# A change to a kernel

A Trainium2 kernel in Tile for eight cores. Each change is traced through the code before it is run; then its result is given, and at the end why.

## The inputs

From the reference program:

~~~python
D_MODEL = 1024
BATCH = 1
SEQ = 1024
DEPTH = 1
HEAD_DIM = 64
DIFF_HEADS = 4
DIFF_VDIM = 2 * HEAD_DIM
DIFF_QK_WIDTH = DIFF_HEADS * 2 * HEAD_DIM
DIFF_WIDTH = DIFF_HEADS * DIFF_VDIM
NA_HEADS = 8
NA_WIDTH = NA_HEADS * HEAD_DIM
MIX_WIDTH = DIFF_WIDTH + NA_WIDTH
IN_COLS = 2 * DIFF_QK_WIDTH + DIFF_WIDTH + 3 * NA_WIDTH
GRID_W = 64
NA_ROWS = 8
NA_COLS = 16
MEM_TOKENS = 256
MEM_HEADS = 4
MEM_HEAD_DIM = 64
MEM_WIDTH = MEM_HEADS * MEM_HEAD_DIM
N_EXPERTS = 32
TOP_K = 4
D_FF = 1024
SWIGLU_LIMIT = 7.0
SWIGLU_ALPHA = 1.702
Q_BLOCK = 128
MOE_BLOCK = 128
RMS_EPS = 1e-5
kernel_name = "hybrid_diffattn_natten_moe_encoder"
_drawn_inputs = setup_float32
def setup_float32(seed: int = 0) -> dict:
    key = jax.random.key(0)
    ks = jax.random.split(key, 24)
    L = DEPTH
    nrm = lambda k, shape, s: jax.random.normal(k, shape, jnp.float32) * s
    gain = lambda k, shape: 1.0 + nrm(k, shape, 0.05)
    return {
        "x": nrm(ks[0], (BATCH, SEQ, D_MODEL), 1.0),
        "mem": nrm(ks[1], (BATCH, MEM_TOKENS, D_MODEL), 1.0),
        "norm_mix_g": gain(ks[2], (L, D_MODEL)),
        "w_in": nrm(ks[3], (L, D_MODEL, IN_COLS), D_MODEL ** -0.5),
        "lambda_q1": nrm(ks[4], (L, HEAD_DIM), 0.1),
        "lambda_k1": nrm(ks[5], (L, HEAD_DIM), 0.1),
        "lambda_q2": nrm(ks[6], (L, HEAD_DIM), 0.1),
        "lambda_k2": nrm(ks[7], (L, HEAD_DIM), 0.1),
        "subln_g": gain(ks[8], (L, DIFF_VDIM)),
        "rpb": nrm(ks[9], (L, NA_HEADS, 2 * NA_ROWS - 1, 2 * NA_COLS - 1), 0.1),
        "w_out": nrm(ks[10], (L, MIX_WIDTH, D_MODEL), MIX_WIDTH ** -0.5),
        "norm_mem_q_g": gain(ks[11], (L, D_MODEL)),
        "norm_mem_kv_g": gain(ks[12], (L, D_MODEL)),
        "w_mq": nrm(ks[13], (L, D_MODEL, MEM_WIDTH), D_MODEL ** -0.5),
        "w_mkv": nrm(ks[14], (L, D_MODEL, 2 * MEM_WIDTH), D_MODEL ** -0.5),
        "w_mo": nrm(ks[15], (L, MEM_WIDTH, D_MODEL), MEM_WIDTH ** -0.5),
        "norm_ffn_g": gain(ks[16], (L, D_MODEL)),
        "w_router": nrm(ks[17], (L, D_MODEL, N_EXPERTS), D_MODEL ** -0.5),
        "b_router": nrm(ks[18], (L, N_EXPERTS), 0.01),
        "w1": nrm(ks[19], (L, N_EXPERTS, D_MODEL, 2 * D_FF), D_MODEL ** -0.5),
        "b1": nrm(ks[20], (L, N_EXPERTS, 2 * D_FF), 0.01),
        "w2": nrm(ks[21], (L, N_EXPERTS, D_FF, D_MODEL), D_FF ** -0.5),
        "b2": nrm(ks[22], (L, N_EXPERTS, D_MODEL), 0.01),
        "norm_final_g": gain(ks[23], (D_MODEL,)),
    }
def setup_float32(seed=0):
    import zlib
    import numpy as np
    out = dict(_drawn_inputs(seed))
    spreads = {}
    factors = {'norm_mem_q_g': 2.988,
     'norm_mem_kv_g': 2.774,
     'b1': 23.273,
     'b2': 26.735,
     'b_router': 3.725}
    for name, (base, spread) in spreads.items():
        noise = np.random.default_rng([zlib.crc32(name.encode()), seed]).standard_normal(out[name].shape)
        drawn = base * np.exp(spread * noise) if base else spread * noise
        out[name] = __import__('jax').numpy.asarray(drawn.astype(out[name].dtype))
    for name, factor in factors.items():
        out[name] = (out[name] * factor).astype(out[name].dtype)
    return out
def setup_inputs():
    return {k: jnp.asarray(v).astype(jnp.bfloat16) for k, v in setup_float32(0).items()}
~~~

## The kernel

This version passes the check below. Parts that the changes do not touch are left out, as marked.

~~~python
from contextlib import ExitStack
import numpy as np
import ml_dtypes
from concourse import mybir, bass
from concourse.libnrt import PhysicalAddress, get_dma_mask_from_physical, logical_to_physical_core_id
F32 = mybir.dt.float32
BF = mybir.dt.bfloat16
HF = mybir.dt.float16
U32 = mybir.dt.uint32
ALU = mybir.AluOpType
ACT = mybir.ActivationFunctionType
AX = mybir.AxisListType
PSUM = bass.MemoryType.PSUM
DRAM = bass.MemoryType.DRAM
NEG = -1e30
GROUPS = [list(range(8))]
CAP = 256
HUGE = 1e30
TINY = 1e-20
EPS = 1e-5
TAKEN, NOTHING = -(2.0 ** 127), -(2.0 ** 126)
ARMS = 128 if all(logical_to_physical_core_id(i, 0, trn_type="TRN2") == logical_to_physical_core_id(i, 1, trn_type="TRN2") for i in range(128)) else 512
ORDER = mybir.DependencyInfo(mybir.DependencyClass.NoSync, mybir.DependencyReason.DATA)
SYNC = mybir.DependencyInfo(mybir.DependencyClass.Sync, mybir.DependencyReason.DATA)
LN8 = -2.0794415416798357
def input_shard_spec():
    e = ("core_a", "core_b", "hbm")
    return {
        "w1": (None, e, None, None),
        "b1": (None, e, None),
        "w2": (None, e, None, None),
        "b2": (None, e, None),
        "rpb": (None, e, None, None),
    }
def _consts():
    bf = ml_dtypes.bfloat16
    p = np.arange(128)
    ident = np.eye(128)
    strict = (p[:, None] < p[None, :]).astype(np.float32)
    ones = np.ones((128, 128))
    iota = np.broadcast_to(np.arange(1, CAP + 1), (128, CAP))
    qc = p % 64
    cs = np.clip(qc - 8, 0, 48)
    kc = np.arange(64)
    colmask = np.where((kc[None] >= cs[:, None]) & (kc[None] < cs[:, None] + 16), 0.0, NEG)
    cb = np.concatenate([strict, ones, iota, colmask], 1).astype(bf)
    tv = np.zeros((128, 8, 4, 3))
    tv[..., 0] = p[:, None, None] + 128 * np.arange(8)[None, :, None]
    tv[..., 2] = 1
    tv = tv.reshape(128, 96).astype(np.float16)
    cf = np.concatenate([ident, np.broadcast_to(np.arange(32), (128, 32)), 1024 + p[:, None], 1152 + p[:, None]], 1)
    pos = np.arange(1024)
    hi, lo = (pos // 128) * 128, pos % 128
    one = np.ones(1024)
    qrow = np.stack([np.stack([hi, lo, one, one]), -np.stack([hi, lo, one, one])]).astype(np.float16)
    krow, tri = [], []
    for h in range(4):
        s = 2.0 ** (-2 * (h + 1))
        krow.append(s * np.stack([one, one, -hi, -lo]))
        tri.append(-2 * s * np.maximum(p[:, None] - p[None, :], 0))
    return ident.astype(bf), cb, tv, cf.astype(np.float32), qrow, np.stack(krow).astype(np.float16), np.stack(tri).astype(bf)
def kernel(tc, ins, outs):
    nc = tc.nc
    PE, DV, SC, GP, SY = nc.tensor, nc.vector, nc.scalar, nc.gpsimd, nc.sync
    id_np, cb_np, tv_np, cf_np, qrow_np, krow_np, tri_np = _consts()
    id_d, cb_d, tv_d, cf_d, qrow_d, krow_d, tri_d = [nc.inline_tensor(a, name=f"const{i}") for i, a in enumerate((id_np, cb_np, tv_np, cf_np, qrow_np, krow_np, tri_np))]
    pid = nc.partition_id()
    hd = pid // 2
    ds = bass.ds
    with ExitStack() as es:
        dram = es.enter_context(tc.tile_pool(name="dram", bufs=1, space=DRAM))
        per = es.enter_context(tc.sbuf_pool(name="per", bufs=1))
        wp = es.enter_context(tc.sbuf_pool(name="wp", bufs=2))
        ps = es.enter_context(tc.psum_pool(name="ps", bufs=2))
        def psS(name):
            return ps.tile([128, 1024], F32, name=name, tag="S", bufs=2)
        def psB(name):
            return ps.tile([128, 512], F32, name=name, tag="b", bufs=4)
        def psT(name, dt=HF):
            return ps.tile([128, 1024], dt, name=name, tag="b", bufs=4)
        def warm(n, after=None, rows=None):
            pw = psB("warm")
            for i in range(n):
                mm = PE.matmul(pw[:], ident[:], cb[:, 0:512] if rows is None else rows, start=True, stop=True, skip_group_check=True)
                if after is not None:
                    tc.add_manual_dep(mm.ins, after.ins.name, ORDER, reason="not earlier")
        ident = per.tile([128, 128], BF, name="ident")
        idh = per.tile([128, 128], HF, name="idh")
        cb = per.tile([128, cb_np.shape[1]], BF, name="cb")
        tvb = per.tile([128, 96], HF, name="tvb")
        cf = per.tile([128, cf_np.shape[1]], F32, name="cf")
        strict = cb[:, 0:128]
        ones = cb[:, 128:256]
        iota = cb[:, 256:256 + CAP]
        colmask = cb[:, 256 + CAP:320 + CAP]
        iota32 = cf[:, 128:160]
        kst = per.tile([128, 2], F32, name="kst")
        x2 = per.tile([128, 1024], F32, name="x2")
        cols = per.tile([128, 121], F32, name="cols")
        gt = per.tile([128, 8, 4], F32, name="gt")
        partial = [dram.tile([1024 + CAP, 512], BF, name=f"partial{i}") for i in range(2)]
        hf_all = dram.tile([1024, 1024], HF, name="hf_all")
        rpd = dram.tile([64 * 1920], BF, name="rpd")
        pa_es = ExitStack()
        pa = pa_es.enter_context(tc.sbuf_pool(name="pa", bufs=1, reuse_waits="tile"))
        P = pa.tile([128, 8, 1024], BF, name="P")
        rows = pa.tile([121, 128], BF, name="rows")
        xown = pa.tile([128, 1024], BF, name="xown")
        win = pa.tile([128, 8, 448], BF, name="win", tag="W")
        rps = pa.tile([64, 15, 31], BF, name="rps")
        qall = pa.tile([128, 3, 1024], HF, name="qall", tag="Q")
        kall = pa.tile([128, 2, 1024], HF, name="kall", tag="K")
        qU, qL, qn = qall[:, 0, :], qall[:, 1, :], qall[:, 2, :]
        kT, kn = kall[:, 0, :], kall[:, 1, :]
        tri = pa.tile([128, 128], BF, name="tri")
        xnT = pa.tile([128, 8, 8, 128], HF, name="xnT", tag="B")
        v2 = pa.tile([128, 8, 256], HF, name="v2")
        o_recv = pa.tile([128, 8, 192], HF, name="o_recv")
        cc_es = ExitStack()
        cc = cc_es.enter_context(tc.collective(replica_groups=GROUPS, shared_outs=[xnT[:], v2[:], o_recv[:]], sems=4))
        def vec(t, r0, name, n):
            SY.dma_start(out=t[r0:r0 + n, :], in_=ins[name][0, :].rearrange("(k p) -> k p", p=128))
        SY.dma_start(out=xown[:], in_=ins["x"][0, ds(pid * 128, 128), :])
        SY.dma_start(out=ident[:], in_=id_d[:, :])
        vec(rows, 96, "norm_mix_g", 8)
        SY.dma_start(out=rps[:].rearrange("p a b -> p (a b)"), in_=ins["rpb"][0, 0, :, :].rearrange("a b -> (a b)").partition_broadcast(64))
        wi = ins["w_in"][0, :, :].rearrange("(k p) c -> p k c", p=128)
        for c0, n, off in ((0, 64, pid * 64), (64, 64, pid * 64 + 1536), (128, 64, pid * 64 + 512), (192, 64, pid * 64 + 2048)):
            SY.dma_start(out=win[:, :, c0:c0 + n], in_=wi[:, :, ds(off, n)])
        SC.preload_act_table_set("natural_log_exp_and_others")
        GP.memset(kst[:, 0:1], EPS)
        GP.memset(kst[:, 1:2], LN8)
        DV.tensor_copy(idh[:], ident[:])
        for t_ in (qall, kall):
            GP.memset(t_[64:128, :, :], 0.0)
        def act_table(name, after):
            pre = SC.preload_act_table_set(name)
            tc.add_manual_dep(pre.ins, after.ins.name, SYNC, reason="the table is loaded here, not earlier")
        def rsqrt(pool, ss, name, w, bias=None):
            ln = pool.tile([128, w], F32, name=name + "l")
            rr = pool.tile([128, w], F32, name=name)
            SC.activation(ln[:], ss, ACT.Ln, bias=kst[:, 0:1])
            if bias is None:
                SC.activation(rr[:], ln[:], ACT.Exp, scale=-0.5)
            else:
                SC.activation(rr[:], ln[:], ACT.Exp, scale=-0.5, bias=bias)
            return rr
        def colrows(lo, hi, src_lo, name):
            pc = ps.tile([128, 128], BF, name=name, tag="b", bufs=4)
            PE.transpose(pc[:, 0:hi - lo], rows[lo:hi, :], ident[src_lo:src_lo + hi - lo, src_lo:src_lo + hi - lo])
            DV.tensor_copy(cols[:, lo:hi], pc[:, 0:hi - lo])
        colrows(96, 104, 96, "pc0")
        gmix = lambda d: cols[:, 96 + d:97 + d]
        gkv = lambda d: cols[:, 104 + d:105 + d]
        gmq = lambda d: cols[:, 112 + d:113 + d]
        scol = cols[:, 120:121]
        junk = pa.tile([128, 1024], BF, name="junk")
        xss = pa.tile([128, 1], F32, name="xss")
        SC.activation(junk[:], xown[:], ACT.Square, scale=1.0 / 32, accum_out=xss[:])
        xrr = rsqrt(pa, xss[:], "xrr", 1)
        xdg = pa.tile([128, 128], HF, name="xdg")
        DV.tensor_scalar(xdg[:], idh[:], xrr[:], None, ALU.mult)
        xs = pa.tile([128, 8, 128], HF, name="xs", tag="Pn", bufs=2)
        pts = [psB(f"pxs{b}") for b in range(2)]
        part = lambda d: pts[d // 2 % 2][:, 256 * (d // 4) + 128 * (d % 2):256 * (d // 4) + 128 * (d % 2) + 128]
        for d in range(8):
            mm = PE.matmul(part(d), xown[:, 128 * d:128 * d + 128], xdg[:], start=True, stop=True, skip_group_check=True)
        warm(11, mm, xown[:, 0:512])
        for d in range(8):
            if d // 2 % 2:
                xs_last = SC.activation(xs[:, d, :], part(d), ACT.Copy, scale=gmix(d))
            else:
                DV.tensor_scalar(xs[:, d, :], part(d), gmix(d), None, ALU.mult)
        for half, sem in ((slice(0, 4), cc.sems[0]), (slice(4, 8), cc.sems[3])):
            inc = cc.remote_dma_broadcast_einops(xnT[:, :, half, :].rearrange("p r d t -> p r (d t)"), xs[:, half, :].rearrange("p d t -> p (d t)"), remote_sem=sem, repeat="R p f -> S p R f")
            cc.wait_inc(sem, inc, acquire=[xnT[:, :, half, :]])
        def later(out, in_):
            d = SY.dma_start(out=out, in_=in_)
            tc.add_manual_dep(d.ins, xs_last.ins.name, SYNC, reason="the tokens go first")
        def vec_later(t, r0, name, n):
            later(t[r0:r0 + n, :], ins[name][0, :].rearrange("(k p) -> k p", p=128))
        later(win[:, :, 256:384], wi[:, :, ds(hd * 128 + 1024, 128)])
        later(win[:, :, 384:448], wi[:, :, ds(pid * 64 + 2560, 64)])
        later(cb[:], cb_d[:, :])
        later(qU[64:68, :], qrow_d[0, :, :])
        later(qL[64:68, :], qrow_d[1, :, :])
        later(kT[64:68, :], krow_d[ds(hd, 1), :, :].rearrange("o a b -> (o a) b"))
        later(tri[:], tri_d[ds(hd, 1), :, :].rearrange("o a b -> (o a) b"))
        later(rows[0:64, :], ins["b1"][0, :, :].rearrange("e (k p) -> (e k) p", p=128))
        later(rows[64:96, :], ins["b2"][0, :, :].rearrange("e (k p) -> (e k) p", p=128))
        vec_later(rows, 104, "norm_mem_kv_g", 8)
        vec_later(rows, 112, "norm_mem_q_g", 8)
        vec_later(rows, 120, "subln_g", 1)
        rp = pa.tile([64, 15, 128], BF, name="rp", tag="C")
        BB = pa.tile([128, 16, 64], BF, name="BB")
        BI = pa.tile([128, 10, 64], BF, name="BI")
        zt = pa.tile([128, 512], BF, name="zt")
        GP.memset(rp[:], 0.0)
        GP.memset(zt[:], 0.0)
        GP.memset(BB[:], 0.0)
        GP.tensor_copy(rp[:, :, 48:79], rps[:])
        SY.dma_start(out=rpd[:].rearrange("(q j) -> q j", q=64), in_=rp[:].rearrange("p a b -> p (a b)"))
        sk = rpd[63:63 + 64 * 1919].rearrange("(q j) -> q j", j=1919)
        for half in range(2):
            b = BB[64 * half:64 * half + 64]
            SY.dma_start(out=b[:, half:half + 14, :], in_=sk[:, 0:1792].rearrange("q (a c) -> q a c", c=128)[:, :, 0:64])
            SY.dma_start(out=b[:, half + 14, :], in_=sk[:, 1792:1856])
        wmq = pa.tile([128, 8, 256], BF, name="wmq")
        later(wmq[:], ins["w_mq"][0, :, :].rearrange("(k p) f -> p k f", p=128))
        wsh = pa.tile([128, 2, 1024], BF, name="wsh", tag="D")
        SY.dma_start(out=wsh[:, 0, :], in_=ins["w_out"][0, ds(pid * 128, 128), :])
        lmb = pa.tile([128, 4, 64], BF, name="lmb")
        for i, n in enumerate(("lambda_q1", "lambda_q2", "lambda_k1", "lambda_k2")):
            SY.dma_start(out=lmb[:, i, :], in_=ins[n][0, :].partition_broadcast(128))
        wkv = pa.tile([128, 8, 512], BF, name="wkv", tag="C")
        SY.dma_start(out=wkv[:], in_=ins["w_mkv"][0, :, :].rearrange("(k p) f -> p k f", p=128))
        mem = pa.tile([128, 2, 1024], BF, name="mem")
        SY.dma_start(out=mem[:], in_=ins["mem"][0, :, :].rearrange("(k p) f -> p k f", p=128))
        wr = pa.tile([128, 8, 32], BF, name="wr")
        SY.dma_start(out=wr[:], in_=ins["w_router"][0, :, :].rearrange("(k p) f -> p k f", p=128))
        brb = pa.tile([128, 32], BF, name="brb")
        lg = pa.tile([128, 36], F32, name="lg")
        lr = pa.tile([128, 36], F32, name="lr")
        top = pa.tile([128, 8], F32, name="top")
        DV.memset(lg[:, 32:36], NOTHING)
        SY.dma_start(out=brb[:], in_=ins["b_router"][0, :].partition_broadcast(128))
        SY.dma_start(out=cf[:], in_=cf_d[:, :])
        SY.dma_start(out=tvb[:], in_=tv_d[:, :])
        paced = []
        def pace(out, in_, after=None):
            d = SY.dma_start(out=out, in_=in_)
            if len(paced) >= 2:
                tc.add_manual_dep(d.ins, paced[-2].name, SYNC, reason="at most two weight loads in flight")
            if after is not None:
                tc.add_manual_dep(d.ins, after.ins.name, SYNC, reason="the exchange goes first")
            paced.append(d.ins)
        def w1load(e, w1, after=()):
            for c in range(8):
                pace(w1[:, c, :], ins["w1"][0, e, 128 * c:128 * (c + 1), :], after[c] if c < len(after) else None)
            return w1
        def w2load(e, w2, after=None):
            for c in range(4):
                pace(w2[:, 2 * c:2 * c + 2, :], ins["w2"][0, e, 256 * c:256 * (c + 1), :].rearrange("(k p) f -> p k f", p=128), after if c < 2 else None)
            return w2
        def zero(i, r):
            pace(partial[i][r:r + 512, :].rearrange("(a p) f -> p a f", p=128), zt[:].unsqueeze(1).to_broadcast([128, 4, 512]))
        W1, W2 = {}, {}
        W1[0] = w1load(0, wp.tile([128, 8, 2048], BF, name="w1_0", tag="w1", bufs=2))
        wout = pa.tile([128, 8, 1024], BF, name="wout", tag="B")
        for c in range(4):
            pace(wout[:, 2 * c:2 * c + 2, :], ins["w_out"][0, 256 * c:256 * c + 256, :].rearrange("(k p) f -> p k f", p=128))
        W1[1] = w1load(1, wp.tile([128, 8, 2048], BF, name="w1_1", tag="w1", bufs=2))
        gff = pa.tile([128, 1024], BF, name="gff")
        SY.dma_start(out=gff[:], in_=ins["norm_ffn_g"][0, :].partition_broadcast(128))
        wmo = pa.tile([128, 2, 1024], BF, name="wmo", tag="K")
        vd = pa.tile([128, 8, 129], HF, name="vd")
        vn = pa.tile([128, 8, 65], HF, name="vn")
        GP.memset(vd[:, :, 128], 1.0)
        GP.memset(vn[:, :, 64], 1.0)
        def na_bias(t):
            if t == 0:
                return BB, 7, 0, 4
            if t == 1:
                return BB, 5, 0, 4
            if t < 6:
                return BI, 0, t - 2, 5
            return (BB, 3, 4, 4) if t == 6 else (BB, 1, 4, 4)
        pkq = {}
        for k0 in (0, 4):
            for h in range(2):
                sl = slice(512 * h, 512 * h + 512)
                for n, c0 in (("k", 128), ("q", 0)):
                    if k0 == 0:
                        pkq[n, h] = psB(f"p{n}{h}")
                    for k in range(k0, k0 + 4):
                        PE.matmul(pkq[n, h][:], win[:, k, c0:c0 + 128], xnT[:, 4 * h:4 * h + 4, k, :], start=k == 0, stop=k == 7)
                if k0:
                    pk, pq = pkq["k", h], pkq["q", h]
                    DV.tensor_copy(kT[0:64, sl], pk[0:64, :])
                    last_kn = DV.tensor_copy(kn[0:64, sl], pk[64:128, :])
                    SC.activation(qU[0:64, sl], pq[0:64, :], ACT.Copy, scale=0.125)
                    SC.activation(qn[0:64, sl], pq[64:128, :], ACT.Copy, scale=0.125)
                    GP.tensor_copy(qL[0:64, sl], qU[0:64, sl])
        def values(t):
            pv = psB(f"pv{t}")
            for j in range(2):
                for k in range(8):
                    PE.matmul(pv[:, 256 * j:256 * j + 192], xnT[:, t + j, k, :], win[:, k, 256:448], start=k == 0, stop=k == 7, skip_group_check=True)
            pvv = pv[:].rearrange("p (j c) -> p j c", j=2)
            DV.tensor_copy(vd[:, t:t + 2, 0:128], pvv[:, :, 0:128])
            return DV.tensor_copy(vn[:, t:t + 2, 0:64], pvv[:, :, 128:192])
        def scores(kt):
            ks = slice(128 * kt, 128 * kt + 128)
            s_ = psS(f"st{kt}")
            for lo, hi, q in ((0, 128 * kt + 128, qU), (128 * kt + 128, 1024, qL)):
                for b0 in (0, 512):
                    a, z = max(lo, b0), min(hi, b0 + 512)
                    if a < z:
                        PE.matmul(s_[:, a:z], kT[:, ks], q[:, a:z], start=True, stop=True, skip_group_check=True)
                    if q is qU and a <= 128 * kt < z:
                        PE.matmul(s_[:, ks], tri[:], ident[:], start=False, stop=True, skip_group_check=True)
            SC.activation(P[:, kt, :], s_[:], ACT.Exp)
        for kt in range(8):
# ... lines 304 to 307 left out
        tc.add_manual_dep(bb.ins, last_v.ins.name, ORDER, reason="keys and values go first")
# ... lines 309 to 312 left out
        lpr = pa.tile([128, 2, 64], F32, name="lpr")
        lam = pa.tile([128, 4], F32, name="lam")
        lp = DV.tensor_tensor(lpr[:], lmb[:, 0:2, :], lmb[:, 2:4, :], ALU.mult)
        tc.add_manual_dep(lp.ins, last_v.ins.name, ORDER, reason="keys and values go first")
# ... lines 317 to 322 left out
        pc = ps.tile([128, 128], BF, name="pc2", tag="b", bufs=4)
        PE.transpose(pc[:, 0:25], rows[96:121, :], ident[96:121, 96:121])
        DV.tensor_copy(cols[:, 104:121], pc[:, 8:25])
        b1v = cols[:, 0:64].rearrange("p (e h f) -> p e h f", e=4, h=2)[:, :, 1, :]
# ... lines 327 to 331 left out
        for d in range(8):
            PE.transpose(pt[:, 128 * d:128 * d + 128], wsh[:, 0, 128 * d:128 * d + 128], ident[:])
        DV.tensor_copy(wsh[:, 1, :], pt[:])
        pv2 = psB("pv2")
        for k in range(8):
            PE.matmul(pv2[:, 0:256], wsh[:, 1, 128 * k:128 * k + 128], wmqg[:, k, :], start=k == 0, stop=k == 7)
        v2s = pa.tile([128, 256], HF, name="v2s")
# ... lines 339 to 341 left out
        xoT = pa.tile([128, 1024], BF, name="xoT")
        pt = psT("pxoT", BF)
        for d in range(8):
            PE.transpose(pt[:, 128 * d:128 * d + 128], xown[:, 128 * d:128 * d + 128], ident[:])
        DV.tensor_copy(xoT[:], pt[:])
        o_send = pa.tile([128, 8, 192], HF, name="o_send")
        rec = pa.tile([128, 16], F32, name="rec")
        def na_tile(t):
# ... lines 350 to 353 left out
            for j in range(nk):
                c = slice(128 * j, 128 * j + 128)
                PE.matmul(n_[:, c], kn[:, (k0 + j) * 128:(k0 + j + 1) * 128], qn[:, qs], start=True, stop=False, skip_group_check=True)
                PE.matmul(n_[:, c], bfl[:, s0 * 64 + 128 * j:s0 * 64 + 128 * j + 128], ident[:], start=False, stop=True, skip_group_check=True)
            Pn = pa.tile([128, 640], BF, name="Pn", tag="Pn", bufs=2)
            SC.activation(Pn[:, 0:nk * 128], n_[:, 0:nk * 128], ACT.Exp)
# ... lines 360 to 373 left out
        mjunk = pa.tile([128, 1024], BF, name="mjunk", tag="xs2")
        mss = pa.tile([128, 2], F32, name="mss")
        for m in range(2):
            st = DV.scalar_tensor_tensor(mjunk[:], mem[:, m, :], 1.0 / 1024, mem[:, m, :], ALU.mult, ALU.mult, accum_out=mss[:, m:m + 1])
            tc.add_manual_dep(st.ins, done[3].ins.name, ORDER, reason="the memory may come late")
        mr = rsqrt(pa, mss[:], "mr", 2)
        mdg = pa.tile([128, 2, 128], HF, name="mdg")
        for m in range(2):
            DV.tensor_scalar(mdg[:, m, :], idh[:], mr[:, m:m + 1], None, ALU.mult)
        okc = pa.tile([128, 4], F32, name="okc")
        okb = pa.tile([128, 1], BF, name="okb")
        oki = pa.tile([128, 1], U32, name="oki")
# ... lines 386 to 393 left out
        qx = pa.tile([128, 256], F32, name="qx")
        pqx = psB("pqx")
        for g in range(2):
            for k in range(8):
                PE.matmul(pqx[:, 128 * g:128 * g + 128], wmqg[:, k, 128 * g:128 * g + 128], xoT[:, 128 * k:128 * k + 128], start=k == 0, stop=k == 7, skip_group_check=True)
        SC.copy(qx[:], pqx[:, 0:256])
        memT = pa.tile([128, 8, 256], HF, name="memT", tag="W")
        for d in range(0, 8, 2):
            pt = psB(f"pmt{d}")
            for j in range(2):
                for m in range(2):
                    PE.matmul(pt[:, 256 * j + 128 * m:256 * j + 128 * m + 128], mem[:, m, 128 * (d + j):128 * (d + j) + 128], mdg[:, m, :], start=True, stop=True, skip_group_check=True)
            for j in range(2):
                SC.activation(memT[:, d + j, :], pt[:, 256 * j:256 * j + 256], ACT.Copy, scale=gkv(d + j))
        mkT = pa.tile([128, 2, 256], HF, name="mkT")
        mv = pa.tile([128, 2, 256], HF, name="mv")
# ... lines 410 to 420 left out
        with tc.If(okv < 128):
            sm = pa.tile([128, 4], F32, name="sm")
            PT = pa.tile([128, 8, 128], BF, name="PT", tag="xs2")
            def safe_rows(s_, n, v, w, dst):
# ... lines 425 to 428 left out
                for j in range(n):
                    PE.transpose(pt[:, 128 * j:128 * j + 128], junk[:, 128 * j:128 * j + 128], ident[:])
                DV.tensor_copy(PT[:, 0:n, :].rearrange("p a b -> p (a b)"), pt[:, 0:128 * n])
                po = psB("posafe")
# ... lines 433 to 436 left out
            for t in range(8):
                qs = slice(128 * t, 128 * t + 128)
                s_ = psS("ssafe")
                for kt in range(8):
                    ks = slice(128 * kt, 128 * kt + 128)
                    PE.matmul(s_[:, ks], (qU if kt >= t else qL)[:, qs], kT[:, ks], start=True, stop=kt != t, skip_group_check=True)
                    if kt == t:
                        PE.matmul(s_[:, ks], ident[:], tri[:], start=False, stop=True, skip_group_check=True)
                safe_rows(s_, 8, lambda j: vd[:, j, :], 128, o_send[:, t, 0:128])
                bt, s0, k0, nk = na_bias(t)
                bfl = bt[:].rearrange("p a b -> p (a b)")
                s_ = psS("nsafe")
                for j in range(nk):
                    c = slice(128 * j, 128 * j + 128)
                    PE.matmul(s_[:, c], qn[:, qs], kn[:, (k0 + j) * 128:(k0 + j + 1) * 128], start=True, stop=False, skip_group_check=True)
                    PE.matmul(s_[:, c], ident[:], bfl[:, s0 * 64 + 128 * j:s0 * 64 + 128 * j + 128], start=False, stop=True, skip_group_check=True)
                safe_rows(s_, nk, lambda j: vn[:, k0 + j, :], 64, o_send[:, t, 128:192])
        inc = cc.remote_dma_broadcast_einops(o_recv[:], o_send[:], remote_sem=cc.sems[2], rearrange="R p S c -> S p R c")
# ... lines 455 to 458 left out
        late = pa.tile([128, 4, 1024], HF, name="late", tag="C")
        mixT, Pm, PmT, hfT = [late[:, i, :] for i in range(4)]
        hfb = pa.tile([128, 1024], HF, name="hfb")[:]
        postq = pa.tile([128, 3, 4, 128], HF, name="postq")
        od, dgo = postq[:, 0, :, :], postq[:, 1, :, :]
        mna = postq[:, 2, :, :].rearrange("p a b -> p (a b)")
        oss = pa.tile([128, 4], F32, name="oss")
        orv = o_recv[:].rearrange("p (h c) f -> p h c f", c=2)
        GP.tensor_copy(mna.rearrange("p (h f) -> p h f", h=8), o_recv[:, :, 128:192])
        for h in range(4):
            first = DV.scalar_tensor_tensor(od[:, h, :], orv[:, h, 1, 0:128], nlam, orv[:, h, 0, 0:128], ALU.mult, ALU.add)
            SC.activation(junk[:, 0:128], od[:, h, :], ACT.Square, scale=128.0 ** -0.5, accum_out=oss[:, h:h + 1])
            if h == 0:
                pace(wmo[:, 0, :], ins["w_mo"][0, 0:128, :], first)
                pace(wmo[:, 1, :], ins["w_mo"][0, 128:256, :], first)
                W2[0] = w2load(0, wp.tile([128, 8, 1024], BF, name="w2_0", tag="w2", bufs=1))
# ... lines 475 to 480 left out
        for b in range(2):
            PE.matmul(px[:, 512 * b:512 * b + 512], ident[:], xown[:, 512 * b:512 * b + 512], start=True, stop=False, skip_group_check=True)
        warm(6)
        pnt = psB("pnt")
        for j in range(4):
            PE.matmul(pnt[:, 128 * j:128 * j + 128], mna[:, 128 * j:128 * j + 128], idh[:], start=True, stop=True, skip_group_check=True)
        SC.copy(mixT[:, 512:1024], pnt[:])
        pdt = psB("pdt")
        for h in range(4):
            PE.matmul(pdt[:, 128 * h:128 * h + 128], od[:, h, :], dgo[:, h, :], start=True, stop=True, skip_group_check=True)
        DV.tensor_scalar(mixT[:, 0:512], pdt[:], scol, None, ALU.mult)
        korder = (4, 5, 6, 7, 0, 1, 2, 3)
        pq = psB("pqm")
        for ks_ in (korder[:4], korder[4:]):
            for k in ks_:
                for g in range(2):
                    PE.matmul(pq[:, 128 * g:128 * g + 128], v2[:, k, 128 * g:128 * g + 128], mixT[:, 128 * k:128 * k + 128], start=(k == 4 and g == 0), stop=k == 3, skip_group_check=True)
            for b in range(2):
                for k in ks_:
                    PE.matmul(px[:, 512 * b:512 * b + 512], mixT[:, 128 * k:128 * k + 128], wout[:, k, 512 * b:512 * b + 512], start=False, stop=False, skip_group_check=True)
        qm = pa.tile([128, 2, 128], HF, name="qm")
        DV.tensor_tensor(qm[:].rearrange("p g t -> p (g t)"), pq[:, 0:256], qx[:], ALU.add)
        pS = psS("pS")
        for h in range(4):
            o = 64 * (h % 2)
            sl_ = (h % 2) * 2 + h // 2
            PE.matmul(pS[:, 256 * sl_:256 * sl_ + 256], qm[o:o + 64, h // 2, :], mkT[o:o + 64, h // 2, :], start=True, stop=True, skip_group_check=True)
        mx = pa.tile([128, 4], F32, name="mx")
        msum = pa.tile([128, 4], F32, name="msum")
        nb = pa.tile([128, 4], F32, name="nb")
        xs1 = pa.tile([128, 3], F32, name="xs1")
# ... lines 512 to 520 left out
        def transpose8(src, dst, name):
            for b, cp in enumerate((DV.tensor_copy, SC.copy)):
                pt = psT(f"{name}{b}")
                for d in range(4):
                    PE.transpose(pt[:, 128 * d:128 * d + 128], src[:, 512 * b + 128 * d:512 * b + 128 * d + 128], idh[:])
                cp(dst[:, 512 * b:512 * b + 512], pt[:, 0:512])
        transpose8(Pm, PmT, "pPmT")
        pom = psB("pom")
        for h in range(4):
# ... lines 530 to 532 left out
            for m in range(2):
                PE.matmul(pom[o:o + 64, 128 * g:128 * g + 128], mv[:, m, 64 * h:64 * h + 64], PmT[:, 256 * sl_ + 128 * m:256 * sl_ + 128 * m + 128], start=m == 0, stop=m == 1, skip_group_check=True)
        omT = pa.tile([128, 2, 128], HF, name="omT")
        DV.tensor_copy(omT[:].rearrange("p g t -> p (g t)"), pom[:, 0:256])
        for b in range(2):
            for k in range(2):
                PE.matmul(px[:, 512 * b:512 * b + 512], omT[:, k, :], wmo[:, k, 512 * b:512 * b + 512], start=False, stop=k == 1, skip_group_check=True)
        xg_ = pa.tile([128, 1024], F32, name="xg_")
        for b in range(2):
# ... lines 542 to 550 left out
        def tokens(b):
            c = slice(512 * b, 512 * b + 512)
            inc = cc.remote_dma_broadcast_einops(hf_all[:, c].rearrange("(r p) f -> r p f", p=128), hfb[:, c], remote_sem=cc.sems[2 * b], repeat="R p f -> S R p f")
            cc.wait_inc(cc.sems[2 * b], inc, acquire=[hf_all[:, c]])
# ... lines 555 to 560 left out
        nv = pa.tile([128, 3], F32, name="nv")
        ge = pa.tile([128, 32], F32, name="ge")
        gs = pa.tile([128, 8, 4], F32, name="gs")
# ... lines 564 to 577 left out
        tc.add_manual_dep(cx.ins, last_exp.ins.name, SYNC, reason="the router goes first")
# ... lines 579 to 583 left out
        mask = pm.tile([128, 32], BF, name="mask")
        gated = DV.tensor_scalar(mask[:], gtf, 0.0, None, ALU.is_gt)
        W2[1] = w2_1 = pm.tile([128, 8, 1024], BF, name="w2_1")
        W1[2] = w1_2 = pm.tile([128, 8, 2048], BF, name="w1_2")
        yT = [pm.tile([128, 8, CAP], BF, name=f"yT{i}") for i in range(2)]
        W2[2] = w2_2 = pm.tile([128, 8, 1024], BF, name="w2_2")
        tv = pm.tile([128, 8, 4, 3], HF, name="tv")
        DV.tensor_copy(tv[:].rearrange("p a b c -> p (a b c)"), tvb[:])
        DV.tensor_copy(tv[:].rearrange("p a b c -> p (a b) c")[:, :, 1], gtf)
        pp = psB("pp")
        PE.matmul(pp[:, 0:32], strict, mask[:], start=True, stop=False, skip_group_check=True)
        for d in range(1, 8):
            PE.matmul(pp[:, 4 * d:32], ones, mask[:, 0:32 - 4 * d], start=False, stop=d == 7, skip_group_check=True)
        pos = pm.tile([128, 32], F32, name="pos")
        DV.scalar_tensor_tensor(pos[:], pp[:, 0:32], 1.0, mask[:], ALU.add, ALU.mult)
# ... lines 599 to 601 left out
        most = pm.tile([128, 1], U32, name="most")
        DV.reduce_max(most[:], pn[:, 0:4], AX.X)
        cnt = pm.tile([128, 4], U32, name="cnt")
        DV.tensor_scalar(cnt[:], pn[:, 0:4], 1.0, float(CAP), ALU.max, ALU.min)
        gfin = pm.tile([128, 1024], BF, name="gfin")
        gact = [pm.tile([128, 8, CAP], BF, name=f"ga{i}") for i in range(2)]
        scr = [[pm.tile([128, CAP], BF, name=f"sc{i}{j}") for i in range(3)] for j in range(2)]
        for t_ in scr[0] + scr[1]:
            GP.memset(t_[:], 0.0)
        ST = CAP // 128
        OHs, xTs, infs, ixs, regs, xgs = {}, {}, {}, {}, {}, {}
        def sized(ap, reg):
            return ap if reg is None else ap.shape_from_register(reg)
        pcol = lambda e, t: pos[:, 4 * t + e:4 * t + e + 1]
        tcol = lambda e, t: tv[:, t, e, :]
        bias = {e: [cols[:, 16 * e:16 * e + 16], cols[:, 64 + 8 * e:72 + 8 * e]] for e in range(4)}
        def onehot(e, ts, pcol=pcol):
            if e not in OHs:
                OHs[e] = pm.tile([128, 8, CAP], BF, name=f"OH{e}", tag="OH", bufs=2)
            for t in ts:
                made = DV.tensor_scalar(OHs[e][:, t, :], iota, pcol(e, t), None, ALU.is_equal)
            return made
        def counts(e):
            regs[e] = []
            for eng in (PE, DV, SC):
                v = eng.value_load(cnt[0:1, e:e + 1], min_val=1, max_val=CAP)
                rg = eng.shape_register(e)
                eng.move_shape([rg], [[(1, v)]])
                regs[e].append(rg)
        def slots(e, tcol=tcol):
            OH = OHs[e]
            pi = psB(f"pi{e}")
            for t in range(8):
                for s in range(ST):
                    PE.matmul(pi[:, 4 * s:4 * s + 3], OH[:, t, 128 * s:128 * s + 128], tcol(e, t), start=t == 0 and s == 0, stop=t == 7, skip_group_check=True)
            inf = pm.tile([128, ST, 3], F32, name=f"inf{e}", tag="inf", bufs=4)
            fx = pm.tile([128, ST], F32, name=f"fx{e}", tag="fx", bufs=4)
            ix = pm.tile([128, ST], U32, name=f"ix{e}", tag="ix", bufs=4)
# ... lines 640 to 644 left out
            tx = pm.tile([128, ST], U32, name=f"tx{e}", tag="tx", bufs=4)
            DV.tensor_copy(tx[:], inf[:, :, 0])
            xgs[e] = []
            for s in range(ST):
                xg = pm.tile([128, 1024], HF, name=f"xg{e}{s}", tag=f"xg{s}{e == 4}", bufs=1 if e == 4 else 2)
# ... lines 650 to 652 left out
        def gather(e):
            xT = pm.tile([128, 8, CAP], BF, name=f"xT{e}", tag="xT", bufs=2)
            last_copy[0] = None
            for s, xg in enumerate(xgs[e]):
                cuts = (0, 4, 8) if e == 0 and s else (0, 8)
                for i, (lo, hi) in enumerate(zip(cuts, cuts[1:])):
                    pt = psT(f"pxT{e}{s}{i}")
                    for d in range(lo, hi):
                        PE.transpose(pt[:, 128 * (d - lo):128 * (d - lo) + 128], xg[:, 128 * d:128 * d + 128], idh[:])
                    c = (SC.copy if s % 2 and i == len(cuts) - 2 else DV.tensor_copy)(xT[:, lo:hi, 128 * s:128 * s + 128], pt[:, 0:128 * (hi - lo)].rearrange("p (d t) -> p d t", t=128))
                    last_copy[0] = last_copy[0] or c
            xTs[e] = xT
        def glu(ph, out, bg, bl, tmp, rD, rA):
            g_, s_, l_ = tmp
            DV.tensor_scalar(sized(g_[:], rD), sized(ph[:, 0:CAP], rD), bg, 7.0, ALU.add, ALU.min)
            SC.activation(sized(s_[:], rA), sized(g_[:], rA), ACT.Silu, scale=1.702)
            DV.tensor_scalar(sized(l_[:], rD), sized(ph[:, 256:256 + CAP], rD), bl, 8.0, ALU.add, ALU.min)
            DV.scalar_tensor_tensor(out, l_[:], -6.0, s_[:], ALU.max, ALU.mult)
        def stage1(e, fs=range(8)):
            w1, xT, act = W1[e], xTs[e], gact[e % 2]
            rP, rD, rA = regs[e]
            b1 = bias[e][0]
            for f in fs:
                ph = psB(f"ph{e}{f}")
                for half in range(2):
                    o = sized(ph[:, 256 * half:256 * half + CAP], rP)
                    for k in range(8):
                        PE.matmul(o, w1[:, k, 1024 * half + 128 * f:1024 * half + 128 * f + 128], sized(xT[:, k, :], rP), start=k == 0, stop=k == 7, skip_group_check=True)
                glu(ph, act[:, f, :], b1[:, f:f + 1], b1[:, 8 + f:9 + f], scr[f % 2], rD, rA)
        last_act, last_copy = [None], [None]
        scat = [[], []]
        def rows_out(e, hb, y, chain=True):
            inf, ix = infs[e], ixs[e]
            new = []
            for s in range(ST):
                pt = psT(f"pyr{e}{s}{hb}", BF)
                for d in range(4):
                    PE.transpose(pt[:, 128 * d:128 * d + 128], y[:, 4 * hb + d, 128 * s:128 * s + 128], ident[:])
                yr = pm.tile([128, 512], BF, name=f"yr{e}{s}{hb}", tag="yr", bufs=4)
                DV.tensor_scalar(yr[:], pt[:, 0:512], inf[:, s, 1:2], None, ALU.mult)
                sc = GP.indirect_dma_start(out=partial[hb][:, :], out_offset=bass.IndirectOffsetOnAxis(ap=ix[:, s:s + 1], axis=0), in_=yr[:], in_offset=None, compute_op=ALU.add)
                for same in new if chain else ():
                    tc.declare_no_dep(sc.ins, same.ins, reason="the slots of one expert are different tokens")
                for prev in scat[hb] if chain else ():
                    tc.add_manual_dep(sc.ins, prev.ins.name, SYNC, reason="the same token may be in both")
                new.append(sc)
            scat[hb] = new
        def stage2(e, after_half=lambda hb: None):
# ... lines 701 to 703 left out
            for hb in range(2):
                for d in range(4 * hb, 4 * hb + 4):
                    py = psB(f"py{e}{d}")
                    o = sized(py[:, 0:CAP], rP)
                    for k in range(8):
                        PE.matmul(o, w2[:, k, 128 * d:128 * d + 128], sized(act[:, k, :], rP), start=k == 0, stop=k == 7, skip_group_check=True)
                    last_act[0] = SC.activation(sized(y[:, d, :], rA), sized(py[:, 0:CAP], rA), ACT.Identity, bias=b2[:, d:d + 1], scale=1.0 / 1.702)
                rows_out(e, hb, y)
                after_half(hb)
# ... lines 713 to 717 left out
        with tc.If(mostv > CAP):
            NP = 1024 // CAP - 1
            posx = pm.tile([128, NP, 4, 8], F32, name="posx")
            for p in range(NP):
                DV.tensor_scalar(posx[:, p], pos[:].rearrange("p (t e) -> p e t", e=4), float(-CAP * (p + 1)), None, ALU.add)
            posf = posx[:].rearrange("p a e t -> p (a e t)")
            tvf = tv[:].rearrange("p t e c -> p t (e c)")
            px8 = pm.tile([128, 8], F32, name="px8")
            tvx = pm.tile([128, 8, 3], HF, name="tvx")
            bx = pm.tile([128, 24], F32, name="bx")
            bf = pm.tile([128, 3], F32, name="bf")
            W1[4], W2[4] = w1_2, w2_1
            with tc.For_i(0, 4 * NP) as i:
# ... lines 731 to 742 left out
                with tc.For_i(0, 8) as f:
# ... lines 744 to 746 left out
                    for half in range(2):
                        for k in range(8):
                            PE.matmul(ph[:, 256 * half:256 * half + CAP], w1[:, k, ds(f * 128 + 1024 * half, 128)], xT[:, k, :], start=k == 0, stop=k == 7, skip_group_check=True)
                    glu(ph, act[:, ds(f, 1), :].rearrange("p o t -> p (o t)"), bf[:, 0:1], bf[:, 1:2], scr[0], None, None)
                with tc.For_i(0, 8) as d:
                    DV.tensor_copy(bf[:, 2:3], bx[:, ds(d + 16, 1)])
                    py = psB("py4")
                    for k in range(8):
                        PE.matmul(py[:, 0:CAP], w2[:, k, ds(d * 128, 128)], act[:, k, :], start=k == 0, stop=k == 7, skip_group_check=True)
                    SC.activation(y[:, ds(d, 1), :].rearrange("p o t -> p (o t)"), py[:, 0:CAP], ACT.Identity, bias=bf[:, 2:3], scale=1.0 / 1.702)
                for hb in range(2):
                    rows_out(4, hb, y, chain=False)
# ... lines 759 to 764 left out
        cnt2 = pm.tile([128, 4], U32, name="cnt2")
        later = DV.tensor_copy(cnt2[:], cnt[:])
        tc.add_manual_dep(later.ins, last_copy[0].ins.name, SYNC, reason="no register loads ahead of the branch")
        cnt = cnt2
        counts(1)
        def front(e, nxt, mid=None):
            ahead = e + 2 if e + 2 < 4 else None
            for f in range(4):
                stage1(e, [f])
                if ahead is not None:
                    if f < 3:
                        onehot(ahead, range(3 * f, min(8, 3 * f + 3)))
                    else:
                        slots(ahead)
            if ahead is not None:
                counts(ahead)
            if mid is not None:
                stage2(mid)
            last = 7 if e else 6
            stage1(e, range(4, last))
            if nxt is not None:
                gather(nxt)
            stage1(e, range(last, 8))
        front(0, 1)
        W1[3] = w1load(3, wp.tile([128, 8, 2048], BF, name="w1_3", tag="w1", bufs=2))
        w2load(2, w2_2)
        front(1, 2, 0)
        W2[3] = w2load(3, wp.tile([128, 8, 1024], BF, name="w2_3", tag="w2", bufs=1))
        pace(gfin[:], ins["norm_final_g"][:].partition_broadcast(128))
        fin = wp.tile([128, 16416], BF, name="fin", tag="w1", bufs=2)
# ... lines 795 to 800 left out
        def send_half(b):
            before = len(nc.cur_bb.bb.instructions)
            inc = cc.remote_dma_broadcast_einops(rs[:, b], partial[b][0:1024, :].rearrange("(s p) f -> s p f", p=128), remote_sem=cc.sems[b], rearrange="R S p f -> S p R f")
            if b == 0:
                for x in nc.cur_bb.bb.instructions[before:]:
                    tc.add_manual_dep(x, scat[1][-1].ins.name, ORDER, reason="the last rows of half 1 go to their queue first")
            cc.wait_inc(cc.sems[b], inc, acquire=[rs[:, b]])
        def to_rank0(b, pay):
            for arm in tc.SwitchCoreId([mybir.EngineType.Pool], n=ARMS):
                rank = arm.logical % 8
                own = arm.logical - rank
                phys = [logical_to_physical_core_id(own + r, arm.node_id_4, trn_type="TRN2") for r in range(8)]
                masks = [get_dma_mask_from_physical(p, phys[0]) for p in phys]
                to = PhysicalAddress.from_phys(phys[0])
                cc.remote_dma(oin[b][:, rank, :], pay, remote_sem=cc.sems[2 + b], pid=to.pnc, routing_id=to.rid, dma_engine_mask=masks[rank])
                if rank == 0:
                    cc.wait_inc(cc.sems[2 + b], sum(bin(m).count("1") for m in masks), acquire=[oin[b]])
# ... lines 818 to 822 left out
        fj = pm.tile([128, 512], BF, name="fj")
        ss3 = pm.tile([128, 4], F32, name="ss3")
        pay = pm.tile([128, 8, 256], BF, name="pay", tag="OH" if CAP == 256 else "pay", bufs=2)
        pay = [pay[:].rearrange("p a b -> p (a b)")[:, 1024 * b:1024 * b + 512 + 2 * b] for b in range(2)]
        act_table("natural_log_exp_and_others", last_act[0])
        for c, (a, z) in enumerate(cuts):
            mm = PE.matmul(px[c][:, 0:z - a], cf[:, 0:128], x2[:, a:z], start=True, stop=False, skip_group_check=True)
            tc.add_manual_dep(mm.ins, last_act[0].ins.name, SYNC, reason="not ahead of the experts")
        warm(12, mm)
        for c, (a, z) in enumerate(cuts):
            b, o = a // 512, a % 512
            for r in range(8):
                mm = PE.matmul(px[c][:, 0:z - a], ident[:], rs[:, b, r, o:o + z - a], start=False, stop=r == 7, skip_group_check=True)
            if c == 0:
                warm(5, mm)
            SC.activation(fj[:, 0:z - a], px[c][:, 0:z - a], ACT.Square, scale=1.0 / 32, accum_out=ss3[:, c:c + 1])
            if c == 1:
# ... lines 840 to 846 left out
        with tc.If(pid == 0):
            fs = pm.tile([128, 8], F32, name="fs")
            DV.tensor_tensor(fs[:], oin[1][:, :, 512], oin[1][:, :, 513], ALU.add)
            r3 = rsqrt(pm, fs[:], "r3", 8)
            ob = wp.tile([128, 8, 1024], BF, name="ob", tag="w1", bufs=2)
            for r in range(8):
                for b in range(2):
                    if r == 0 and b == 0:
                        SC.activation(ob[:, r, 0:512], oin[b][:, r, 0:512], ACT.Copy, scale=r3[:, r:r + 1])
                    else:
                        DV.tensor_scalar(ob[:, r, 512 * b:512 * b + 512], oin[b][:, r, 0:512], r3[:, r:r + 1], None, ALU.mult)
                SY.dma_start(out=outs[0][0, 128 * r:128 * r + 128, :], in_=ob[:, r, :])
# ... lines 859 to 861 left out
~~~

## The check

Each version is built for the chip and then run in the instruction-level simulator with its race detector on. The run must end, and the outputs must be finite and agree with the reference within bounds. A version can fail by a data race, a semaphore race, a deadlock, NaN or inf, wrong values, a read of memory that it has not written, or a refusal by the build. The simulator fills memory that was never written with NaN and refuses most reads of bytes that still belong to an earlier tile. Tile gives a tile its slot at its first write; tiles of one tag take their slots in the order in which the code first writes them, while other ready work may be reordered; a deadlock over slots is found when the kernel is built.

## Change 1, to the kernel above

~~~diff
--- before.py
+++ after.py
@@ -14,7 +14,7 @@
 DRAM = bass.MemoryType.DRAM
 NEG = -1e30
 GROUPS = [list(range(8))]
-CAP = 256
+CAP = 128
 HUGE = 1e30
 TINY = 1e-20
 EPS = 1e-5
@@ -81,7 +81,7 @@
         def warm(n, after=None, rows=None):
             pw = psB("warm")
             for i in range(n):
-                mm = PE.matmul(pw[:], ident[:], cb[:, 0:512] if rows is None else rows, start=True, stop=True, skip_group_check=True)
+                mm = PE.matmul(pw[:, 0:448], ident[:], cb[:, 0:448] if rows is None else rows[:, 0:448], start=True, stop=True, skip_group_check=True)
                 if after is not None:
                     tc.add_manual_dep(mm.ins, after.ins.name, ORDER, reason="not earlier")
         ident = per.tile([128, 128], BF, name="ident")
~~~

### Trace

1. The diff.
 - `CAP = 256` becomes 128. It touches `iota` and `colmask` in `cb`, the height of `partial`, `OH`, `xT`, `yT`, `gact`, `scr`, `ST`, `NP`, the clamp of `cnt`, the test `mostv > CAP` and the tag of `pay`.
 - `warm` writes `pw[:, 0:448]` and streams 448 columns of `cb` or `rows`. It touches one bank of tag `b`.

2. Constants. Does the host array agree with the slices? `cb_np` joins 128 + 128 + CAP + 64 columns, so 448. `iota = cb[:, 256:384]` and `colmask = cb[:, 384:448]` match that order. The values 1..128 are exact in bf16. The old `cb[:, 0:512]` would have run past the end; the second hunk stops exactly at 448.

3. `warm`. The call with `xown[:, 0:512]` is re-sliced to 448 columns, written by the first DMA. The others read `cb`, filled by `later(cb[:], cb_d[:, :])` in full. The output is 1792 bytes of a 2048-byte bank, and no printed line reads `pw`.

4. Slots. `ST = CAP // 128` is 1. In `slots` the matmuls run t=0 (start), t=4, t=7 (stop), into `pi[:, 0:3]` only. `inf` is [128,1,3], and `tx` [128,1] takes `inf[:, :, 0]`, also [128,1]. Lines 640-644, which form `ix`, are left out. The spare rows offered by `cf` are 1024+p and 1152+p; `partial` now has 1152 rows, so the first column ends at 1151 and fits. The second would not fit, but `ix` has only one column to fill.

5. `gather`. With s=0 only, `cuts` is (0, 8) for every expert, including e=0. Eight transposes of 128 fp16 columns fill 2048 bytes, one bank. The copy writes `xT[:, 0:8, 0:128]`, all of xT. `last_copy[0]` still receives the first copy.

6. `stage1` and `glu`. `cnt` is clamped to 1..128 and `value_load` uses `max_val=CAP`, so they agree. Outputs sit at ph columns 0:128 and 256:384. The second half's start clears the bits of the bank, but the first half has finished accumulating by then, and the Trainium skill says that clearing touches the bits, not the data. `scr` is memset over its new width, so the full-width `scalar_tensor_tensor` reads written bytes.

7. Is the branch `mostv > CAP` now taken? 1024 tokens with top 4 make 4096 assignments over 32 experts, a mean of exactly 128. Unless all are equal, some expert exceeds 128, so at least one core surely enters. Its lines 731-742 are partly unseen, so the printed part carries the argument.

8. Coverage there. `NP` is 7 and the loop makes 28 trips. Pass p=0 subtracts 128, p=3 subtracts 512, p=6 subtracts 896. Positions 129..256, 513..640 and 897..1024 map onto 1..128, so the passes cover every position up to 1024 once. Unselected tokens have pos 0, which goes negative and matches nothing. `posx` grows only to 896 bytes.

9. Compute there. `xT[:, k, :]` and `act[:, k, :]` have 128 columns, and `py[:, 0:CAP]` agrees. `act` is filled over f=0..7 and `y` over d=0..7 before `rows_out(4, ...)`. `W1[4]` and `W2[4]` are `w1_2` and `w2_1`, tiles that Tile tracks against later loads.

10. Do scatters lose additions? With `chain=False` no `declare_no_dep` is called, so the accesses to `partial[hb]` keep their tracked dependencies, and a loop back edge separates trips. In `rows_out(0..3)` one scatter per half is issued. `new` is empty when it is made, so `same` never runs, while `prev` from the preceding expert is awaited. That is stricter than with two slots.

11. `pay`. `tag="OH" if CAP == 256 else "pay"` now gives its own tag: 4096 bytes times 2 bufs. OH, xT, yT and gact each shrink 4 KiB, so space falls overall. The slices end at 512 and 1538 of 2048 columns. The separate tag also removes a reuse of the OH slots.

12. `stage2` lines 701-703 and `slots` 640-644 are left out and not judged. `y` beyond the count is read by the transposes; its initialisation is not shown, though on an overflowing core the branch first writes all 128 columns of its own `y`, likely one of these tiles.

13. Weighing. No printed shape or index still requires 256. The riskiest new access is the overflow path, now executed; `float(-CAP * (p + 1))` with `NP = 1024 // CAP - 1` closes its coverage, and unchained tracked scatters close its accumulation. The residual risk is in unseen lines of that path and its run time over 28 trips. The forecast is a pass.

Verdict before the run: it passes the check (chance of passing: 75 in 100).

### Result

The version passed the check.

## Why change 1 passed

A near version read memory that it had not written, or went out of bounds:

~~~text
concourse.bass_interp.WorkerFailure: Worker process crashed during simulation: 1 (exit code 1), 2 (exit code 1), 3 (exit code 1), 4 (exit code 1), 5 (exit code 1), 6 (exit code 1), 7 (exit code 1), 8 (exit code 1)
Worker 1 raised RuntimeError: Attempt to read data for sbuf tensor cb_114 (id: 8) accessed memory that's uninitialized
(The other workers' errors are in this exception's `raised`, and on stderr.)
~~~

From that version to this one:

~~~diff
--- before.py
+++ after.py
@@ -82,5 +82,5 @@
             pw = psB("warm")
             for i in range(n):
-                mm = PE.matmul(pw[:, 0:448], ident[:], cb[:, 0:448], start=True, stop=True, skip_group_check=True)
+                mm = PE.matmul(pw[:, 0:448], ident[:], cb[:, 0:448] if rows is None else rows[:, 0:448], start=True, stop=True, skip_group_check=True)
                 if after is not None:
                     tc.add_manual_dep(mm.ins, after.ins.name, ORDER, reason="not earlier")
~~~

The place where it could most easily break is `warm`. With `CAP` at 128, `cb_np` has 128 + 128 + 128 + 64 = 448 columns, so a read of `cb[:, 0:512]` would pass its end; both operands are therefore cut to 448. The choice of operand matters as well. The first call, `warm(11, mm, xown[:, 0:512])`, stands before `later(cb[:], cb_d[:, :])`, the only printed write of `cb`, and that load also waits for `xs_last`. The line keeps `cb[:, 0:448] if rows is None else rows[:, 0:448]`, so this call streams `xown`, which the first `SY.dma_start` filled. The later `warm` calls stand after the load of `cb`, and Tile's tracking makes them wait for it.

The near version differs only in that line: it drops `rows` and always streams `cb`. Its message names `cb_114` as uninitialized. The reader is not named, but the two versions differ only for a call that passes `rows`, and that first call is the only such call printed; every other printed call follows the load.

The deciding rule comes from the message and the stated check: a plain matmul's read of bytes never written is refused. Tile orders a reader only after writers that stand earlier in the code; it does not bring a later load forward.

On a chip. No chip run of this version is shown, and a pass in the simulator leaves that open.

The trace in hindsight. Step 3 decided it: it takes `xown` "written by the first DMA" for the first call and `cb` from `later` for the others, which is what the near version loses. Step 2's sum, 448, recounts correctly. One remark is false: step 7 calls lines 731-742 partly unseen, but all twelve of them are left out.

Step 13 ranks the overflow path as riskiest, while the near failure lay in `warm`. Step 12 guesses at `y`, whose choice in the overflow loop and whose initialisation are left out; step 7's entry into the branch rests on a test whose `mostv` is not printed. The pass settles for the simulator that the 28 trips on any overflowing core, the single spare-row column and the left-out lines of `slots` and `stage2` meet the check with these inputs.

To carry over. When a constant changes the width of a shared table and a helper's operand is re-sliced, check both that the slice fits and, for each call, that the operand actually chosen is written earlier in the code.
